# A change to a kernel

A Trainium2 kernel in raw Bass. Each change is traced through the code before it is run; then its result is given, and at the end why.

## The inputs

From the reference program:

~~~python
D_MODEL = 2048
BATCH = 1
SEQ = 512
DEPTH = 1
GLA_HEADS = 4
GLA_DK = 128
GLA_DV = 256
GLA_RANK = 16
GLA_GATE_NORM = 16.0
GLA_CHUNK = 64
SWA_HEADS = 16
SWA_KV_HEADS = 2
SWA_HEAD_DIM = 64
WINDOW = 128
ROPE_THETA = 10000.0
D_FF = 5632
CONV_WIDTH = 3
EPS = 1e-6
NEG_INF = -1e30
GLA_QK_W = GLA_HEADS * GLA_DK
GLA_V_W = GLA_HEADS * GLA_DV
SWA_Q_W = SWA_HEADS * SWA_HEAD_DIM
SWA_KV_W = SWA_KV_HEADS * SWA_HEAD_DIM
MIX_WIDTH = GLA_V_W + SWA_Q_W
IN_SPLITS = (GLA_QK_W, GLA_QK_W, GLA_V_W, GLA_V_W, GLA_RANK, SWA_Q_W, SWA_KV_W, SWA_KV_W)
IN_WIDTH = GLA_QK_W * 2 + GLA_V_W * 2 + GLA_RANK + SWA_Q_W + SWA_KV_W * 2
kernel_name = "hymba_gla_swa_sink_convffn"
_drawn_inputs = setup_inputs
def setup_inputs(seed: int = 0) -> dict:
    key = jax.random.key(seed)
    ks = jax.random.split(key, 18)
    f32 = jnp.float32
    def nrm(k, shape, scale):
        return jax.random.normal(k, shape, dtype=f32) * scale
    x = jax.random.normal(ks[0], (BATCH, SEQ, D_MODEL), dtype=f32)
    offset = jax.random.randint(ks[1], (BATCH, 1), 0, 1024, dtype=jnp.int32)
    positions = offset + jnp.arange(SEQ, dtype=jnp.int32)[None, :]
    return {
        "x": x,
        "positions": positions,
        "attn_norm": 1.0 + nrm(ks[2], (DEPTH, D_MODEL), 0.02),
        "w_in": nrm(ks[3], (DEPTH, D_MODEL, IN_WIDTH), D_MODEL ** -0.5),
        "w_a_up": nrm(ks[4], (DEPTH, GLA_RANK, GLA_QK_W), GLA_RANK ** -0.5),
        "b_a_up": nrm(ks[5], (DEPTH, GLA_QK_W), 0.1),
        "gla_norm": 1.0 + nrm(ks[6], (DEPTH, GLA_DV), 0.02),
        "sinks": nrm(ks[7], (DEPTH, SWA_HEADS), 0.5),
        "w_out": nrm(ks[8], (DEPTH, MIX_WIDTH, D_MODEL), MIX_WIDTH ** -0.5),
        "ffn_norm": 1.0 + nrm(ks[9], (DEPTH, D_MODEL), 0.02),
        "w_gate": nrm(ks[10], (DEPTH, D_MODEL, D_FF), D_MODEL ** -0.5),
        "w_up": nrm(ks[11], (DEPTH, D_MODEL, D_FF), D_MODEL ** -0.5),
        "conv_w": nrm(ks[12], (DEPTH, CONV_WIDTH, D_FF), CONV_WIDTH ** -0.5),
        "conv_b": nrm(ks[13], (DEPTH, D_FF), 0.01),
        "w_down": nrm(ks[14], (DEPTH, D_FF, D_MODEL), D_FF ** -0.5),
        "final_norm": 1.0 + nrm(ks[15], (D_MODEL,), 0.02),
    }
def setup_inputs(seed=0):
    import zlib
    import numpy as np
    out = dict(_drawn_inputs(seed))
    spreads = {}
    factors = {'attn_norm': 3.042,
     'b_a_up': 2.957,
     'gla_norm': 6.344,
     'sinks': 64.0,
     'ffn_norm': 3.981,
     'conv_b': 30.061,
     'final_norm': 7.564}
    for name, (base, spread) in spreads.items():
        noise = np.random.default_rng([zlib.crc32(name.encode()), seed]).standard_normal(out[name].shape)
        drawn = base * np.exp(spread * noise) if base else spread * noise
        out[name] = __import__('jax').numpy.asarray(drawn.astype(out[name].dtype))
    for name, factor in factors.items():
        out[name] = (out[name] * factor).astype(out[name].dtype)
    return out
~~~

## The kernel

This version passes the check below. Parts that the changes do not touch are left out, as marked.

~~~python
from contextlib import ExitStack
import numpy as np
import concourse.bass as bass
from concourse import mybir
F32 = mybir.dt.float32
F32R = mybir.dt.float32r
I32 = mybir.dt.int32
U32 = mybir.dt.uint32
ALU = mybir.AluOpType
ACT = mybir.ActivationFunctionType
AX = mybir.AxisListType
P = 128
SEQ, DM = 512, 2048
TT = SEQ // P
KT = DM // P
NW = 512
QC = 4
GH, DK, DV, RANK, CH = 4, 128, 256, 16, 64
NCH = SEQ // CH
SH, KVH, HD, WIN = 16, 2, 64, 128
# ... lines 21 to 25 left out
C_GA = 3072
C_SQ = C_GA + RANK
C_SK = C_SQ + SH * HD
SMALL = RANK + 2 * KVH * HD
Q_KQ = 4
Q_REST = Q_KQ + 8
Q_OUT = 36
# ... lines 33 to 37 left out
S_GLA = 72
S_KROPE = 84
S_QROPE = (97, 113)
S_SWA = 106
UNITS = KVH * TT * 4
R_ATTN, R_FFN, R_GN, R_BA, R_ALL = 0, 16, 32, 34, 38
TWO_PI = 6.283185307179586
TP1 = 6.28125
TP2 = float(np.float32(0.0019350051879882812))
TP3 = float(np.float32(TWO_PI - TP1 - TP2))
MAGIC = 12582912.0
PI_IN = 3.1415925
Y_ACT = 768
# ... lines 51 to 57 stand in the diff
    top = [(nc.sbuf_base + 63) // 64 * 64]
    def place(name, shape, dt=F32, at=None):
        size = 4 * int(np.prod(shape[1:]))
        off = top[0] if at is None else at
        if at is None:
            top[0] += (size + 31) // 32 * 32
        return nc.alloc_sbuf_tensor_at(name, shape, dt, offset=off), off
    raw, _ = place("raw", [P, 2, QC * NW])
    whi, _ = place("whi", [P, 2, QC * NW], F32R)
    wlo, _ = place("wlo", [P, 2, QC * NW], F32R)
    ahi, _ = place("actT_hi", [P, KT, SEQ], F32R)
    alo, _ = place("actT_lo", [P, KT, SEQ], F32R)
    hres, o_w = place("hres", [P, TT, DM])
    kq, _ = place("kq", [P, 8, SEQ], at=o_w)
    v, _ = place("v", [P, TT, GH * DV], at=o_w + 4 * 8 * SEQ)
    sq, o_q = place("sq", [P, 8, SEQ])
    hT_hi, _ = place("hT_hi", [P, 4, SEQ], F32R, at=o_q)
    hT_lo, _ = place("hT_lo", [P, 4, SEQ], F32R, at=o_q + 4 * 4 * SEQ)
    ident, _ = place("ident", [P, P])
    swa_mask, _ = place("swa_mask", [P, 2 * WIN])
    gla_mask, _ = place("gla_mask", [P, P])
    cosT, _ = place("cosT", [P, SEQ])
    sinT, _ = place("sinT", [P, SEQ])
    keep, _ = place("keep", [P, SEQ])
    pc, _ = place("param_cols", [P, R_ALL])
    cw, _ = place("conv_cols", [P, 4, FT])
    sink_b, _ = place("sink_b", [P, SH])
    nsink, _ = place("nsink", [P, SH])
    trig_sb, _ = place("trig_sb", [P, 2])
    mhalf, _ = place("mhalf", [P, TT])
    ones, _ = place("ones", [P, P])
    rB, _ = place("rstd_bcast", [P, SEQ])
    ss, _ = place("ss", [P, TT, 4])
    ms, _ = place("ms", [P, TT])
    rstd, _ = place("rstd", [P, TT])
# ... lines 93 to 98 stand in the diff
    g_ss, g_ms, g_rs = g_small[:, 16:18], g_small[:, 18:20], g_small[:, 20:22]
    s_small, _ = place("swa_small", [P, 3, 5, 2])
    rtmp, o_rt = place("rtmp", [P, SEQ])
    bc, o_g = place("bc", [P, SEQ])
    t1, _ = place("t1", [P, SEQ])
    t2, _ = place("t2", [P, SEQ])
    t3, _ = place("t3", [P, SEQ])
    kdT, _ = place("kdT", [P, 2, TT, DK])
    S, _ = place("S", [P, 2, DV])
    sT, _ = place("sT", [P, 2, P])
    on, _ = place("on", [P, 2, DV])
    prob, o_p = place("prob", [P, 3, 2, 2 * WIN])
    pT, _ = place("pT", [P, 2, 4, P], at=o_g + 4 * SEQ)
    assert top[0] <= nc.sbuf_usable_end, (top[0], nc.sbuf_usable_end)
    diag, _ = place("diag", [P, TT, P], at=o_g)
    junk, _ = place("junk", [P, 2, SEQ], at=o_g + 20 * SEQ)
    prow, _ = place("prow", [P, 3, P], at=o_g + 2048)
    ang, _ = place("ang", [P, SEQ], at=o_g + 4096)
    turns, _ = place("turns", [P, SEQ], at=o_g + 6144)
    posb, _ = place("posb", [P, SEQ], I32, at=o_g + 8192)
    kraw, _ = place("kraw", [P, SEQ], at=o_p)
    gsil, _ = place("gsil", [P, 4, SEQ], at=o_g + 16 * SEQ)
    conv, _ = place("conv", [P, 2, SEQ], at=o_g + 4 * SEQ)
    gate, _ = place("gate", [P, 2, SEQ], at=o_rt)
    sg, _ = place("sg", [P, 4, SEQ], at=o_g + 3 * 4 * SEQ)
    fgain, _ = place("fgain", [P, DM], at=o_g + 7 * 4 * SEQ)
    assert o_g + 11 * 4 * SEQ <= top[0]
    psA = ctx.enter_context(nc.psum_tensor("psA", [P, 4, 512], F32))
    psB = ctx.enter_context(nc.psum_tensor("psB", [P, 4, 512], F32))
    ps = (psA, psB)
    def sem(name):
        return ctx.enter_context(nc.semaphore(name))
    raw_loaded = [sem(f"raw_loaded{i}") for i in range(2)]
    hi_done, lo_done = sem("hi_done"), sem("lo_done")
    quad_used = sem("quad_used")
    x_loaded = [sem(f"x_loaded{n}") for n in range(4)]
    x_back = [sem(f"x_back{t}") for t in range(TT)]
    rows_loaded, small_loaded = sem("rows_loaded"), sem("small_loaded")
    ident_ready, masks_ready = sem("ident_ready"), sem("masks_ready")
    pool_step, setup_step = sem("pool_step"), sem("setup_step")
    rows_turned, cols_ready = sem("rows_turned"), sem("cols_ready")
# ... lines 140 to 145 stand in the diff
    u_turned, u_hi, u_lo = sem("u_turned"), sem("u_hi"), sem("u_lo")
    proj_done, proj_free = sem("proj_done"), sem("proj_free")
    z_done, z_abs, z_exp, z_ln, z_min, z_la = (sem(n) for n in ("z_done", "z_abs", "z_exp", "z_ln", "z_min", "z_la"))
    bcum, e_pos, e_neg, to_last, e_last, e_dec = (sem(n) for n in ("bcum", "e_pos", "e_neg", "to_last", "e_last", "e_dec"))
    q_e, k_d, k_e, kd_turned, kd_ready = (sem(n) for n in ("q_e", "k_d", "k_e", "kd_turned", "kd_ready"))
    st_done, st_ready, gla_mm, kv_done, s_ready = (sem(n) for n in ("st_done", "st_ready", "gla_mm", "kv_done", "s_ready"))
    o_done, o_sq, o_ms, o_rstd, o_norm, o_turned, o_ready = (
        sem(n) for n in ("o_done", "o_sq", "o_ms", "o_rstd", "o_norm", "o_turned", "o_ready"))
    rope_step, k_ready, q_ready = sem("rope_step"), sem("k_ready"), sem("q_ready")
    sc_done, mx_done, negm, sinkm, p_exp, sink_exp = (sem(n) for n in ("sc_done", "mx_done", "negm", "sinkm", "p_exp", "sink_exp"))
    den, rden, p_ready, p_turned, pT_ready, pv_done, so_ready = (
        sem(n) for n in ("den", "rden", "p_ready", "p_turned", "pT_ready", "pv_done", "so_ready"))
    gate_silu, gla_mixed = sem("gate_silu"), sem("gla_mixed")
    mix_hi, mix_lo = sem("mix_hi"), sem("mix_lo")
    bank_done, bank_free = sem("bank_done"), sem("bank_free")
    conv_in, conv_mid, silu_done, h_hi, h_lo = (sem(n) for n in ("conv_in", "conv_mid", "silu_done", "h_hi", "h_lo"))
    gain_loaded, y_ready, stored = sem("gain_loaded"), sem("y_ready"), sem("stored")
    w_in_r = w_in.rearrange("o (c p) n -> p (o c) n", p=P)
# ... lines 164 to 172 left out
    def quad(t, slot, width=NW):
        return t[:, slot, 0:QC * width].rearrange("p (c n) -> p c n", c=QC)
    def proj_full(eng, G, f):
        if f < 3:
            eng.wait_ge(proj_done, 2 + 3 * (G - 1) + f + 1)
        else:
            eng.wait_ge(quad_used, 4 * G + 4)
# ... lines 180 to 186 left out
    def _(sp):
        def load(q, src, slot, first=False):
            sp.lower_ap_dma(src)
            if not first:
                sp.wait_ge(lo_done, q - 1)
            sp.dma_start(quad(raw, slot), src).then_inc(raw_loaded[slot], 16)
        def load_narrow(q):
# ... lines 194 to 201 stand in the diff
                sp.dma_start(prow[R_ATTN:R_ATTN + 16, 0, :], attn_norm.rearrange("o (r c) -> (o r) c", c=P)).then_inc(rows_loaded, 16)
                sp.dma_start(prow[R_FFN:R_FFN + 16, 0, :], ffn_norm.rearrange("o (r c) -> (o r) c", c=P)).then_inc(rows_loaded, 16)
                sp.dma_start(prow[R_GN:R_GN + 2, 0, :], gla_norm.rearrange("o (r c) -> (o r) c", c=P)).then_inc(rows_loaded, 16)
                sp.dma_start(prow[R_BA:R_BA + 4, 0, :], b_a_up.rearrange("o (r c) -> (o r) c", c=P)).then_inc(rows_loaded, 16)
                for tap in range(3):
# ... lines 207 to 214 stand in the diff
                load(Q_KQ + 4 * i + j, w_in_r[:, QC * j:QC * j + QC, bass.ds(C_GK - NW * i, NW)], j % 2)
        for n, (col, _) in enumerate(groups):
            for j in range(4):
                load(Q_REST + 4 * n + j, w_in_r[:, QC * j:QC * j + QC, col:col + NW], j % 2)
        with sp.Fori(0, 4) as n:
            for j in range(4):
                kt = (8 + QC * j) % KT
                load(Q_OUT + 4 * n + j, w_out_r[:, kt:kt + QC, bass.ts(n, NW)], j % 2)
# ... lines 223 to 233 left out
        for n in range(4):
            load(Q_LAST + n, w_down_r[:, QC * (FB - 1):QC * FB, NW * n:NW * n + NW], n % 2)
        for t in range(TT):
            sp.wait_ge(y_ready, 2 * t + 2)
            sp.wait_ge(y_act, t + 1)
            sp.dma_start(out_r[:, t, :], hres[:, t, :]).then_inc(stored, 16)
        sp.wait_ge(stored, 16 * TT)
    @block.gpsimd
    def _(pool):
        steps = [0]
        def step(ins):
# ... lines 245 to 258 stand in the diff
                                pattern=[[1, 2 * WIN]], channel_multiplier=-1))
        pool.affine_select(out=swa_mask[:, :], in_=swa_mask[:, :], compare_op=ALU.is_ge, fill=NEG, base=WIN,
                           pattern=[[-1, 2 * WIN]], channel_multiplier=1).then_inc(masks_ready, 1)
        step(pool.memset(gla_mask[:, :], 1.0))
        step(pool.affine_select(out=gla_mask[:, :], in_=gla_mask[:, :], compare_op=ALU.is_ge, fill=0.0, base=0,
                                pattern=[[1, P]], channel_multiplier=-1))
        pool.memset(gla_mask[0:CH, CH:P], 0.0).then_inc(masks_ready, 1)
        pool.memset(sT[:, :, :], 0.0).then_inc(masks_ready, 1)
        step(pool.memset(keep[:, :], 1.0))
# ... lines 268 to 282 left out
        def scale_silu(b):
            for j in range(4):
                pool.wait_ge(silu_done, 4 * b + j + 1)
                pool.tensor_tensor(sg[:, j, :], sg[:, j, :], rB[:, :], ALU.mult).then_inc(silu_scaled, 1)
        pool.wait_ge(rb_ready, 2)
        scale_silu(0)
        with pool.Fori(1, FB) as b:
            scale_silu(b)
        pool.wait_ge(gain_loaded, 16)
        for n in range(3):
            for t in range(TT):
                pool.wait_ge(sq_sum, 32 + TT * n + t + 1)
                col = slice(NW * n, NW * n + NW)
                pool.tensor_tensor(hres[:, t, col], hres[:, t, col], fgain[:, col], ALU.mult).then_inc(hg_ready, 1)
        for t in range(TT):
            inverse_root(2 * TT + t, ms[:, t:t + 1], rstd[:, t:t + 1])
# ... lines 299 to 305 stand in the diff
        def square_sum(t, n, count, j):
            if not isinstance(count, int) or count >= 2:
                act.wait_ge(sq_sum, count - 1)
            act.activation(junk[:, j, :], hres[:, t, NW * n:NW * n + NW], ACT.Square,
                           accum_out=ss[:, t, n:n + 1]).then_inc(sq_sum, 1)
        def u_split_hi(r, ft):
            act.wait_ge(u_turned, KT * r + ft + 1)
            act.activation(ahi[:, (ft, (8 + ft) % KT)[r], :], psB[:, ft % 4, :], ACT.Copy,
                           scale=pc[:, (R_ATTN, R_FFN)[r] + ft:(R_ATTN, R_FFN)[r] + ft + 1]).then_inc(u_hi, 1)
        split_hi(0, 0, QC * SMALL, used=False)
        act.wait_ge(cols_ready, 2)
        for ft in range(KT):
            u_split_hi(0, ft)
# ... lines 319 to 332 stand in the diff
                act.activation(t1[:, :], psB[:, 0, :], ACT.Abs, bias=pc[:, R_BA + h:R_BA + h + 1]).then_inc(z_abs, 1)
                act.wait_ge(z_abs, h + 1)
# ... lines 335 to 341 stand in the diff
                last = bc[:, :].rearrange("p (n c) -> p n c", c=CH)[:, :, CH - 1:CH].rearrange("p n c -> p (n c)")
# ... lines 343 to 363 stand in the diff
            act.wait_ge(negm, u + 1)
            for e in range(2):
                act.activation(prob[:, u % 3, e, c0:], prob[:, u % 3, e, c0:], ACT.Exp,
                               bias=s_small[:, u % 3, 1, e:e + 1], scale=HD ** -0.5,
                               accum_out=s_small[:, u % 3, 3, e:e + 1]).then_inc(p_exp, 1)
            act.wait_ge(sinkm, u + 1)
            act.activation(s_small[:, u % 3, 2, :], s_small[:, u % 3, 2, :], ACT.Exp).then_inc(sink_exp, 1)
        def swa_pT(u):
# ... lines 372 to 375 left out
            act.activation(pT[:, u % 2, a:, :], psB[:, 2, :].rearrange("p (a q) -> p a q", q=P)[:, a:, :], ACT.Copy)\
               .then_inc(pT_ready, 1)
        def swa_out(u):
            _, n, tile = unit_of(u)
            act.wait_ge(pv_done, u + 1)
# ... lines 381 to 392 stand in the diff
                swa_pT(s - S_SWA - 2)
            if 0 <= s - S_SWA - 3 < UNITS:
                swa_out(s - S_SWA - 3)
        def gate_silu_part(g):
            for f in range(4 * g, 4 * g + 4):
# ... lines 398 to 419 stand in the diff
        def mix_tile(m):
            kt = (8 + m) % KT
            if kt >= 8:
                act.activation(ahi[:, kt, :], sq[:, kt - 8, :], ACT.Copy).then_inc(mix_hi, 1)
            else:
# ... lines 425 to 443 stand in the diff
                split_hi(Q_OUT + 13 + ft // 3, (1 + ft // 3) % 2)
        split_hi(Q_FFN + 1, 1)
        for ft in range(12, KT):
            u_split_hi(1, ft)
        for t in range(TT):
            square_sum(t, 3, 28 + t, t % 2)
        for j in range(2, 4):
            split_hi(Q_FFN + j, j % 2)
        def gate_in(b, j, g):
            act.wait_ge(bank_free, 4 * g + j + 1)
            if not isinstance(b, int) or b or j >= 2:
                act.wait_ge(silu_done, 4 * b + j - 1)
            act.activation(conv[:, j % 2, :], gate[:, j % 2, :], ACT.Identity, scale=cw[:, 2, bass.ds(4 * b + j, 1)],
                           bias=cw[:, 3, bass.ds(4 * b + j, 1)]).then_inc(conv_in, 1)
# ... lines 458 to 460 left out
        def gate_evac(b, g, first=False):
# ... lines 462 to 474 left out
        gate_evac(0, 4, first=True)
# ... lines 476 to 505 left out
    def _(dve):
        setups = [0]
        def step(ins):
            setups[0] += 1
            ins.then_inc(setup_step, 1)
            dve.wait_ge(setup_step, setups[0])
        def split_lo(q, slot, n=QC * NW):
            dve.wait_ge(hi_done, q + 1)
            dve.tensor_tensor(wlo[:, slot, 0:n], raw[:, slot, 0:n], whi[:, slot, 0:n].bitcast(F32), ALU.subtract)\
               .then_inc(lo_done, 1)
# ... lines 516 to 525 left out
        def u_split_lo(r, ft):
            g = (R_ATTN, R_FFN)[r] + ft
            dve.wait_ge(u_hi, KT * r + ft + 1)
            to = (ft, (8 + ft) % KT)[r]
            dve.scalar_tensor_tensor(out=alo[:, to, :], in0=psB[:, ft % 4, :], scalar=pc[:, g:g + 1],
                                     in1=ahi[:, to, :].bitcast(F32), op0=ALU.mult, op1=ALU.subtract).then_inc(u_lo, 1)
        def spread_rstd(r):
# ... lines 533 to 535 left out
            dve.tensor_copy(rB[:, :], psB[:, 0, :]).then_inc(rb_ready, 1)
        dve.wait_ge(rows_turned, 3)
        dve.tensor_copy(pc[:, :], psA[:, 0, 0:R_ALL]).then_inc(cols_ready, 1)
        dve.tensor_copy(cw[:, :, :], psA[:, 0, 64:64 + 4 * FT].rearrange("p (a f) -> p a f", a=4)).then_inc(cols_ready, 1)
        split_lo(0, 0, QC * SMALL)
# ... lines 541 to 562 stand in the diff
                dve.wait_ge(z_abs, h + 1)
# ... lines 564 to 581 stand in the diff
                dve.tensor_tensor(t3[:, :], t3[:, :], kh, ALU.mult).then_inc(k_d, 1)
                dve.wait_ge(e_neg, h + 1)
                dve.tensor_tensor(kh, kh, t2[:, :], ALU.mult).then_inc(k_e, 1)
        def gla_scores(m):
            dve.wait_ge(st_done, m + 1)
            if m >= 2:
                dve.wait_ge(gla_mm, m - 1)
            dve.copy_predicated(sT[:, m % 2, :], gla_mask[:, :].bitcast(U32), psB[:, 1, 0:P])\
               .then_inc(st_ready, 1)
        def gla_state(h, n):
            if n == 7:
                return
            kv = psB[:, 3, 0:DV]
            new = S[:, (n + 1) % 2, :]
            dve.wait_ge(kv_done, 7 * h + n + 1)
            if n == 0:
                if h >= 1:
                    dve.wait_ge(o_done, TT * h)
                dve.tensor_copy(new, kv).then_inc(s_ready, 1)
            else:
                dve.wait_ge(e_dec, h + 1)
                dve.wait_ge(s_ready, 7 * h + n)
                dve.scalar_tensor_tensor(out=new, in0=S[:, n % 2, :], scalar=dec[:, h % 2, n:n + 1], in1=kv,
                                         op0=ALU.mult, op1=ALU.add).then_inc(s_ready, 1)
        def gla_ms(m):
            dve.wait_ge(o_sq, m + 1)
            if m >= 2:
                dve.wait_ge(o_rstd, m - 1)
            dve.tensor_scalar(g_ms[:, m % 2:m % 2 + 1], g_ss[:, m % 2:m % 2 + 1], 1.0 / DV, EPS, ALU.mult, ALU.add).then_inc(o_ms, 1)
        def gla_out(m):
            h, c = m // TT, m % TT
            dve.wait_ge(o_turned, m + 1)
            for j in range(2):
                ins = dve.tensor_scalar(v[:, c, DV * h + P * j:DV * h + P * j + P], psB[:, 0, P * j:P * j + P],
                                        pc[:, R_GN + j:R_GN + j + 1], None, ALU.mult)
            ins.then_inc(o_ready, 1)
        rope_steps = [0]
        def rope(src, part):
            if part == 0:
                for a in range(0, P, 64):
                    dve.tensor_tensor(rtmp[a:a + 32, :], src[a + 32:a + 64, :], sinT[a + 32:a + 64, :], ALU.mult)
                    ins = dve.tensor_tensor(rtmp[a + 32:a + 64, :], src[a:a + 32, :], sinT[a:a + 32, :], ALU.mult)
# ... lines 624 to 631 left out
        def swa_max(u):
            i, n, tile = unit_of(u)
            c0 = 0 if n else WIN
            k = s_small[:, u % 3, :, :]
            dve.wait_ge(sc_done, u + 1)
            if u >= 3:
                dve.wait_ge(p_turned, u - 2)
            for e in range(2):
                dve.tensor_tensor_reduce(out=prob[:, u % 3, e, c0:], in0=psB[:, e, c0:256],
                                         in1=swa_mask[:, c0:], scale=1.0, scalar=-3e38, op0=ALU.add, op1=ALU.max,
                                         accum_out=k[:, 0, e:e + 1]).then_inc(mx_done, 1)
            dve.wait_ge(mx_done, 2 * u + 2)
            hs = slice(2 * tile, 2 * tile + 2)
            dve.scalar_tensor_tensor(out=k[:, 1, :], in0=k[:, 0, :], scalar=-HD ** -0.5, in1=nsink[:, hs],
                                     op0=ALU.mult, op1=ALU.min).then_inc(negm, 1)
            dve.wait_ge(negm, u + 1)
            dve.tensor_tensor(k[:, 2, :], sink_b[:, hs], k[:, 1, :], ALU.add).then_inc(sinkm, 1)
        def swa_norm(u):
            c0 = 0 if unit_of(u)[1] else WIN
            k = s_small[:, u % 3, :, :]
            dve.wait_ge(p_exp, 2 * u + 2)
            dve.wait_ge(sink_exp, u + 1)
            dve.tensor_tensor(k[:, 3, :], k[:, 3, :], k[:, 2, :], ALU.add).then_inc(den, 1)
            dve.wait_ge(den, u + 1)
            dve.reciprocal(k[:, 4, :], k[:, 3, :]).then_inc(rden, 1)
            dve.wait_ge(rden, u + 1)
            for e in range(2):
# ... lines 659 to 676 stand in the diff
                dve.wait_ge(trig_ready, 2)
                rope(kraw[:, :], 0)
            if k == 1:
                ins = rope(kraw[:, :], 1)
                rope_steps[0] += 1
# ... lines 682 to 687 left out
            for g in range(2):
                k = s - S_QROPE[g]
                if 0 <= k < 8:
                    f = 4 * g + k // 2
                    if k == 0:
                        dve.wait_ge(proj_free, pf_after(4 + g + 1))
                    if k % 2 == 0:
                        if f:
                            dve.wait_ge(q_ready, f)
# ... lines 697 to 724 stand in the diff
                dve.wait_ge(gla_mixed, f + 1)
            else:
                dve.wait_ge(o_turned, GH * TT)
            dve.tensor_tensor(gsil[:, f, :], psA[:, f, :], rB[:, :], ALU.mult).then_inc(g_scaled, 1)
        def mix_gate(f):
            dve.wait_ge(gate_silu, f + 1)
            tile = v[:, :, P * f:P * f + P]
            dve.tensor_tensor(tile, tile, gsil[:, f % 4, :].rearrange("p (t c) -> p t c", t=TT), ALU.mult).then_inc(gla_mixed, 1)
# ... lines 733 to 751 stand in the diff
            dve.wait_ge(mix_hi, m + 1)
            if kt >= 8:
                dve.tensor_tensor(alo[:, kt, :], sq[:, kt - 8, :], ahi[:, kt, :].bitcast(F32), ALU.subtract).then_inc(mix_lo, 1)
            else:
                dve.tensor_tensor(alo[:, kt, :].rearrange("p (t c) -> p t c", t=TT), v[:, :, P * kt:P * kt + P],
                                  ahi[:, kt, :].bitcast(F32).rearrange("p (t c) -> p t c", t=TT), ALU.subtract).then_inc(mix_lo, 1)
        mix_tile(0)
        mix_tile(1)
        gate_scale(1, 0)
        gate_scale(1, 1)
        mix_tile(2)
# ... lines 763 to 781 stand in the diff
                split_lo(Q_OUT + 13 + ft // 3, (1 + ft // 3) % 2)
        for t in range(TT):
            add_h(t, slice(3 * NW, DM), 3, Q_OUT + 15, 0)
        split_lo(Q_FFN + 1, 1)
        for ft in range(12, KT):
# ... lines 787 to 789 left out
        split_lo(Q_FFN + 2, 0)
        spread_rstd(1)
        split_lo(Q_FFN + 3, 1)
        def gate_evac(b, g, q_last):
            def scale(j):
# ... lines 795 to 859 left out
    def _(pe):
        def three(dst, a, b, first, last):
            pe.matmul(dst, a[0], b[0], start=first, stop=False, skip_group_check=True)
            pe.matmul(dst, a[0], b[1], start=False, stop=False, skip_group_check=True)
            return pe.matmul(dst, a[1], b[0], start=False, stop=last, skip_group_check=True)
        def weights(slot, c, a, n, width=NW):
            return tuple(quad(w, slot, width)[:, c, a:a + n] for w in (whi, wlo))
        def acts(k, a=0, n=SEQ):
            return ahi[:, k, a:a + n], alo[:, k, a:a + n]
# ... lines 869 to 888 left out
        pe.wait_ge(ident_ready, 2)
        pe.wait_ge(rows_loaded, 16 * 8)
        pe.transpose(psA[:, 0, 0:R_ALL], prow[0:R_ALL, 0, :], ident[0:R_ALL, 0:R_ALL]).then_inc(rows_turned, 1)
        for m in range(2):
            pe.transpose(psA[:, 0, 64 + 88 * m:64 + 88 * m + 88], prow[0:88, 1 + m, :], ident[0:88, 0:88]).then_inc(rows_turned, 1)
        for ft in range(4):
            turn_u(0, ft)
        pe.wait_ge(cols_ready, 2)
        for k in range(KT):
            q, c = k // QC, k % QC
            if c == 0:
# ... lines 900 to 919 stand in the diff
                for c in range(QC):
                    n = QC * j + c
                    k, first, last = kts[n], n == 0, n == KT - 1
                    if ready:
                        ready(n)
                    for f in range(4):
                        if first and free:
                            free(f)
                        if kind == "token":
# ... lines 929 to 931 left out
                        if last and f < 3:
                            ins.then_inc(done, 1)
                    if c == QC - 1:
                        ins.then_inc(quad_used, 1)
                    if extras:
                        extras(4 * (q0 + j) + c)
        def turns_before(s):
            return max(0, (s - (S_GLA + 3) + 1) // 2)
        def gla_prep(h, k, s):
# ... lines 941 to 947 stand in the diff
                        pe.wait_ge(o_ready, turns_before(s))
                pe.matmul(psB[:, 0, :], wau[:, DK * h:DK * h + DK], alow[:, :], start=True, stop=True).then_inc(z_done, 1)
            if k == 4:
                pe.wait_ge(k_d, h + 1)
                if turns_before(s):
                    pe.wait_ge(o_ready, turns_before(s))
                for t in range(TT):
                    ins = pe.transpose(psB[:, 0, DK * t:DK * t + DK], t3[:, P * t:P * t + P], ident[:, :])
                ins.then_inc(kd_turned, 1)
        def gla_scores(m):
            h, c = m // TT, m % TT
            pe.wait_ge(k_e, h + 1)
            pe.wait_ge(q_e, h + 1)
            if m == 0:
                pe.wait_ge(masks_ready, 4)
            if m >= 1:
                pe.wait_ge(st_ready, m)
            pe.matmul(psB[:, 1, 0:P], kq[:, h, P * c:P * c + P], kq[:, 4 + h, P * c:P * c + P],
                      start=True, stop=True).then_inc(st_done, 1)
        def gla_step(h, n):
# ... lines 968 to 983 left out
            if n < 7:
# ... lines 985 to 987 left out
                rows = slice(CH * b, CH * b + CH)
# ... lines 989 to 999 left out
        def swa_scores(u):
# ... lines 1001 to 1010 left out
            for e in range(2):
                rows = slice(HD * e, HD * e + HD)
# ... lines 1013 to 1057 left out
        for n, (_, kind) in enumerate(groups):
# ... lines 1059 to 1111 left out
def kernel(**inputs):
# ... lines 1113 to 1123 left out
    part = _np.arange(P)
# ... lines 1125 to 1132 left out
~~~

## The check

Each version is built for the chip and then run in the instruction-level simulator with its race detector on. The run must end, and the outputs must be finite and agree with the reference within bounds. A version can fail by a data race, a semaphore race, a deadlock, NaN or inf, wrong values, a read of memory that it has not written, or a refusal by the build. The simulator fills memory that was never written with NaN and refuses most reads of bytes that still belong to an earlier tile. The race detector takes semaphore waits and drains, with what follows from them, as order. Queue order serves between TensorE's matmuls and transposes, except in the row-tile case below; on another engine it does not order a compute instruction's write after an earlier compute instruction's read, whatever the distance. It also counts as data races, when nothing orders them, two engines on one PSUM bank and 32-partition quadrant, reads included; two matmuls from different row tiles of one tiling mode into one bank and quadrant; and two Pool instructions in which different Q7 cores both read or both write the same 16 partitions, the cores being counted from each operand's start partition. A wait on an engine's compute instruction covers its earlier compute instructions. Most reads of SBUF or PSUM bytes last written under another tensor's name are refused, padding included.

## Change 1, to the kernel above

~~~diff
--- before.py
+++ after.py
@@ -51,7 +51,7 @@
 def unit_of(u):
     return u // 16, (u % 16) // 4, 4 * (u // 16) + u % 4
 def loaded(q):
-    return 16 * (q // 2 + 1) + (16 * min(q // 2 + 1, 2) if isinstance(q, int) else 0)
+    return 16 * (q // 2 + 1) + 32 * min(q // 2 + 1, 2)
 def build(nc, x, positions, attn_norm, w_in, w_a_up, b_a_up, gla_norm, sinks, w_out, ffn_norm,
           w_gate, w_up, conv_w, conv_b, w_down, final_norm, trig, out):
     ctx = ExitStack()
@@ -93,6 +93,7 @@
     kdup, _ = place("kdup", [P, KVH, SEQ])
     sv, _ = place("sv", [P, TT, KVH * HD])
     alow, _ = place("a_lowT", [RANK, SEQ])
+    atok, _ = place("a_low", [P, TT, RANK])
     wau, _ = place("w_a_up_sb", [RANK, GH * DK])
     g_small, _ = place("gla_small", [P, 8 + 8 + 2 + 2 + 2])
     dec = g_small[:, 0:16].rearrange("p (a n) -> p a n", a=2)
@@ -140,6 +141,7 @@
     sin_in, sin_out, trig_ready = sem("sin_in"), sem("sin_out"), sem("trig_ready")
     sq_sum, ms_step, ms_ready = sem("sq_sum"), sem("ms_step"), sem("ms_ready")
     rstd_ready, diag_ready = sem("rstd_ready"), sem("diag_ready")
+    a_ready, a_turned, alow_ready = sem("a_ready"), sem("a_turned"), sem("alow_ready")
     rb_done, rb_ready = sem("rb_done"), sem("rb_ready")
     silu_scaled, conv_done = sem("silu_scaled"), sem("conv_done")
     g_scaled, hg_ready, y_act = sem("g_scaled"), sem("hg_ready"), sem("y_act")
@@ -194,8 +196,9 @@
             if q >= 2:
                 sp.wait_ge(lo_done, q - 1)
             dst = quad(raw, q % 2, SMALL)
-            sp.dma_start(dst[:, :, 0:RANK], w_in_r[:, QC * q:QC * q + QC, C_GA:C_GA + RANK]).then_inc(raw_loaded[q % 2], 16)
-            sp.dma_start(dst[:, :, RANK:SMALL], w_in_r[:, QC * q:QC * q + QC, C_SK:C_SK + SMALL - RANK]).then_inc(raw_loaded[q % 2], 16)
+            rows = w_in_r[:, QC * q:QC * q + QC, :]
+            for to, col, n in ((0, C_SK, P), (P, C_GA, RANK), (P + RANK, C_SK + P, P)):
+                sp.dma_start(dst[:, :, to:to + n], rows[:, :, col:col + n]).then_inc(raw_loaded[q % 2], 16)
         for n in range(4):
             sp.dma_start(hres[:, :, NW * n:NW * n + NW], x_r[:, :, NW * n:NW * n + NW]).then_inc(x_loaded[n], 16)
             if n == 0:
@@ -207,8 +210,9 @@
                     sp.dma_start(prow[44 * (tap % 2):44 * (tap % 2) + 44, 1 + tap // 2, :],
                                  conv_w[0, tap, :].rearrange("(r c) -> r c", c=P)).then_inc(rows_loaded, 16)
                 sp.dma_start(prow[44:88, 2, :], conv_b.rearrange("o (r c) -> (o r) c", c=P)).then_inc(rows_loaded, 16)
-                load_narrow(0)
-        for q in range(1, Q_KQ):
+            if n < 2:
+                load_narrow(n)
+        for q in range(2, Q_KQ):
             load_narrow(q)
         with sp.Fori(0, 2) as i:
             for j in range(4):
@@ -245,14 +249,14 @@
             steps[0] += 1
             ins.then_inc(pool_step, 1)
             pool.wait_ge(pool_step, steps[0])
+        step(pool.memset(ident[:, :], 0.0))
+        pool.affine_select(out=ident[:, :], in_=ident[:, :], compare_op=ALU.not_equal, fill=1.0, base=0,
+                           pattern=[[-1, P]], channel_multiplier=1).then_inc(ident_ready, 1)
+        pool.memset(ones[:, :], 1.0).then_inc(ident_ready, 1)
         pool.dma_start(trig_sb[:, :], trig).then_inc(small_loaded, 16)
         pool.dma_start(posb[:, :], positions.partition_broadcast(P).rearrange("p o s -> p (o s)")).then_inc(small_loaded, 16)
         pool.dma_start(sink_b[:, :], sinks.partition_broadcast(P).rearrange("p o s -> p (o s)")).then_inc(small_loaded, 16)
         pool.dma_start(wau[:, :], w_a_up.rearrange("o r n -> (o r) n")).then_inc(small_loaded, 16)
-        step(pool.memset(ident[:, :], 0.0))
-        pool.affine_select(out=ident[:, :], in_=ident[:, :], compare_op=ALU.not_equal, fill=1.0, base=0,
-                           pattern=[[-1, P]], channel_multiplier=1).then_inc(ident_ready, 1)
-        pool.memset(ones[:, :], 1.0).then_inc(ident_ready, 1)
         step(pool.memset(mhalf[:, :], -0.5))
         step(pool.memset(swa_mask[:, :], 0.0))
         step(pool.affine_select(out=swa_mask[:, :], in_=swa_mask[:, :], compare_op=ALU.is_gt, fill=NEG, base=0,
@@ -299,7 +303,7 @@
     @block.scalar
     def _(act):
         def split_hi(q, slot, n=QC * NW, used=True):
-            act.wait_ge(raw_loaded[slot], loaded(q) if isinstance(q, int) else 8 * (q - slot) + 48)
+            act.wait_ge(raw_loaded[slot], loaded(q) if isinstance(q, int) else 8 * (q - slot) + 80)
             if used:
                 act.wait_ge(quad_used, q - 1)
             act.activation(whi[:, slot, 0:n], raw[:, slot, 0:n], ACT.Copy).then_inc(hi_done, 1)
@@ -319,14 +323,10 @@
             if ft % 4 == 0:
                 act.wait_ge(x_loaded[ft // 4], 16)
             square_sum(ft % 4, ft // 4, ft, ft % 2)
-            if ft == 1:
+            if ft == 3:
                 split_hi(1, 1, QC * SMALL, used=False)
             if ft in (8, 12):
                 split_hi(ft // 4, ft // 4 % 2, QC * SMALL)
-        act.wait_ge(small_loaded, 64)
-        act.wait_ge(sin_in, 1)
-        act.activation(sinT[:, :], ang[:, :], ACT.Sin, scale=trig_sb[:, 1:2]).then_inc(sin_out, 1)
-        act.activation(cosT[:, :], ang[:, :], ACT.Sin, scale=0.5).then_inc(sin_out, 1)
         def gla_prep(h, k):
             if k == 0:
                 act.wait_ge(z_done, h + 1)
@@ -335,7 +335,7 @@
                 act.activation(t1[:, :], t1[:, :], ACT.Exp, scale=-1.0).then_inc(z_exp, 1)
                 act.wait_ge(z_exp, h + 1)
                 act.activation(t1[:, :], t1[:, :], ACT.Ln, bias=1.0).then_inc(z_ln, 1)
-            if k == 1:
+            if k == 2:
                 act.wait_ge(bcum, h + 1)
                 act.activation(t1[:, :], bc[:, :], ACT.Exp, scale=1.0 / 16).then_inc(e_pos, 1)
                 act.activation(t2[:, :], bc[:, :], ACT.Exp, scale=-1.0 / 16).then_inc(e_neg, 1)
@@ -343,21 +343,22 @@
                 if h >= 2:
                     act.wait_ge(s_ready, 7 * (h - 1))
                 act.activation(dec[:, h % 2, :], last, ACT.Exp, scale=1.0 / 16).then_inc(e_dec, 1)
+            if k == 3:
                 act.wait_ge(to_last, h + 1)
                 act.activation(t3[:, :], t3[:, :], ACT.Exp, scale=1.0 / 16).then_inc(e_last, 1)
             if k == 4:
                 act.wait_ge(kd_turned, h + 1)
                 act.activation(kdT[:, h % 2, :, :], psB[:, 0, :].rearrange("p (t d) -> p t d", d=DK), ACT.Copy)\
                    .then_inc(kd_ready, 1)
-        def gla_norm_out(m):
-            src = psB[:, 2, 0:DV]
+        def gla_square(m):
             act.wait_ge(o_done, m + 1)
             if m >= 2:
                 act.wait_ge(o_turned, m - 1)
                 act.wait_ge(o_ms, m - 1)
-            act.activation(on[:, m % 2, :], src, ACT.Square, accum_out=g_ss[:, m % 2:m % 2 + 1]).then_inc(o_sq, 1)
+            act.activation(on[:, m % 2, :], psB[:, 2, 0:DV], ACT.Square, accum_out=g_ss[:, m % 2:m % 2 + 1]).then_inc(o_sq, 1)
+        def gla_norm_out(m):
             act.wait_ge(o_rstd, m + 1)
-            act.activation(on[:, m % 2, :], src, ACT.Copy, scale=g_rs[:, m % 2:m % 2 + 1]).then_inc(o_norm, 1)
+            act.activation(on[:, m % 2, :], psB[:, 2, 0:DV], ACT.Copy, scale=g_rs[:, m % 2:m % 2 + 1]).then_inc(o_norm, 1)
         def swa_exp(u):
             w = unit_of(u)[1] > 0
             c0 = 0 if w else WIN
@@ -381,12 +382,13 @@
             act.activation(sq[:, tile, P * n:P * n + P], psB[:, 3, 0:P], ACT.Copy)\
                .then_inc(so_ready, 1)
         def extras(s):
+            m = s - S_GLA
+            if 0 <= m < 8 * GH and m % 2 == 1:
+                gla_square(m // 2)
+                gla_norm_out(m // 2)
             for h in range(GH):
                 if 0 <= s - (S_PREP + 8 * h) < 8:
                     gla_prep(h, s - (S_PREP + 8 * h))
-            m = s - S_GLA
-            if 0 <= m < 8 * GH and m % 2 == 1:
-                gla_norm_out(m // 2)
             if 0 <= s - S_SWA < UNITS:
                 swa_exp(s - S_SWA)
             if 0 <= s - S_SWA - 2 < UNITS:
@@ -398,22 +400,28 @@
                 act.wait_ge(g_scaled, f + 1)
                 act.activation(gsil[:, f % 4, :], gsil[:, f % 4, :], ACT.Silu).then_inc(gate_silu, 1)
         split_hi(4, 0)
+        split_hi(5, 1)
+        act.wait_ge(small_loaded, 64)
+        act.wait_ge(sin_in, 1)
+        act.activation(sinT[:, :], ang[:, :], ACT.Sin, scale=trig_sb[:, 1:2]).then_inc(sin_out, 1)
+        act.activation(cosT[:, :], ang[:, :], ACT.Sin, scale=0.5).then_inc(sin_out, 1)
         with act.Fori(0, 2) as i:
-            for j in range(4):
+            for j in range(1, 5):
                 split_hi(Q_KQ + 1 + 4 * i + j, (j + 1) % 2)
         for n, (_, kind) in enumerate(groups):
             for j in range(4):
                 q = Q_REST + 4 * n + j
-                if q + 1 < Q_OUT:
+                if Q_REST < q < Q_OUT - 1:
                     split_hi(q + 1, (j + 1) % 2)
                 for s in range(4 * q, 4 * q + 4):
+                    if s == 4 * Q_REST + 16 * n + 15 and kind == "v":
+                        for f in range(4):
+                            proj_full(act, 3 + n, f)
+                            act.activation(v[:, f, NW * n:NW * n + NW], psA[:, f, :], ACT.Copy, scale=rstd[:, f:f + 1])\
+                               .then_inc(proj_free, 1)
                     extras(s)
                 if n == 5 and j == 0:
                     gate_silu_part(0)
-            if kind == "v":
-                for f in range(4):
-                    proj_full(act, 3 + n, f)
-                    act.activation(v[:, f, NW * n:NW * n + NW], psA[:, f, :], ACT.Copy, scale=rstd[:, f:f + 1]).then_inc(proj_free, 1)
         split_hi(Q_OUT, 0)
         act.wait_ge(quad_used, Q_OUT)
         act.wait_ge(so_ready, UNITS)
@@ -425,19 +433,24 @@
                 act.wait_ge(gla_mixed, kt + 1)
                 act.activation(ahi[:, kt, :].rearrange("p (t c) -> p t c", t=TT), v[:, :, P * kt:P * kt + P], ACT.Copy)\
                    .then_inc(mix_hi, 1)
-        for m in range(4):
+        for m in range(KT):
+            if m == 4:
+                gate_silu_part(1)
             mix_tile(m)
-        gate_silu_part(1)
-        for m in range(4, KT):
-            mix_tile(m)
-        with act.Fori(0, 3) as n:
+            if m % 4 == 3:
+                split_hi(Q_OUT + m // 4 + 1, (m // 4 + 1) % 2)
+        def h_square(n, t):
+            act.wait_ge(bank_free, 4 * n + t + 1)
+            act.wait_ge(sq_sum, 16 + 4 * n + t - 1)
+            act.activation(junk[:, t % 2, :], hres[:, t, bass.ts(n, NW)], ACT.Square,
+                           accum_out=ss[:, t, bass.ds(n, 1)]).then_inc(sq_sum, 1)
+        for t in range(TT):
+            h_square(0, t)
+        with act.Fori(1, 3) as n:
             for j in range(4):
                 split_hi(Q_OUT + 1 + 4 * n + j, (j + 1) % 2)
             for t in range(TT):
-                act.wait_ge(bank_free, 4 * n + t + 1)
-                act.wait_ge(sq_sum, 16 + 4 * n + t - 1)
-                act.activation(junk[:, t % 2, :], hres[:, t, bass.ts(n, NW)], ACT.Square,
-                               accum_out=ss[:, t, bass.ds(n, 1)]).then_inc(sq_sum, 1)
+                h_square(n, t)
         for ft in range(12):
             u_split_hi(1, ft)
             if ft % 3 == 1:
@@ -541,22 +554,14 @@
         dve.wait_ge(cols_ready, 2)
         for ft in range(KT):
             u_split_lo(0, ft)
-            if ft == 1:
+            if ft == 3:
                 split_lo(1, 1, QC * SMALL)
             if ft in (8, 12):
                 split_lo(ft // 4, ft // 4 % 2, QC * SMALL)
+        split_lo(4, 0)
         for t in range(TT):
             mean_square(0, t, 12 + t + 1)
         spread_rstd(0)
-        dve.wait_ge(small_loaded, 64)
-        step(dve.tensor_scalar(ang[:, :], posb[:, :], trig_sb[:, 0:1], None, ALU.mult))
-        step(dve.tensor_scalar(turns[:, :], ang[:, :], 1.0 / TWO_PI, MAGIC, ALU.mult, ALU.add))
-        step(dve.tensor_scalar(turns[:, :], turns[:, :], -MAGIC, None, ALU.add))
-        for part in (TP1, TP2, TP3):
-            step(dve.scalar_tensor_tensor(out=ang[:, :], in0=turns[:, :], scalar=-part, in1=ang[:, :],
-                                          op0=ALU.mult, op1=ALU.add))
-        dve.tensor_scalar(ang[:, :], ang[:, :], PI_IN, -PI_IN, ALU.min, ALU.max).then_inc(sin_in, 1)
-        dve.tensor_scalar(nsink[:, :], sink_b[:, :], -1.0, None, ALU.mult).then_inc(trig_ready, 1)
         def gla_prep(h, k):
             kh, qh = kq[:, h, :], kq[:, 4 + h, :]
             if k == 0:
@@ -564,18 +569,20 @@
                 if h >= 1:
                     dve.wait_ge(e_neg, h)
                 dve.tensor_scalar(t2[:, :], psB[:, 0, :], pc[:, R_BA + h:R_BA + h + 1], 0.0, ALU.add, ALU.min).then_inc(z_min, 1)
+            if k == 1:
                 dve.wait_ge(z_min, h + 1)
                 dve.wait_ge(z_ln, h + 1)
                 dve.tensor_tensor(t2[:, :], t2[:, :], t1[:, :], ALU.subtract).then_inc(z_la, 1)
                 dve.wait_ge(z_la, h + 1)
                 dve.tensor_tensor_scan(bc[:, :], keep[:, :], t2[:, :], 0.0, ALU.mult, ALU.add).then_inc(bcum, 1)
-            if k == 1:
+            if k == 2:
                 dve.wait_ge(bcum, h + 1)
                 if h >= 1:
                     dve.wait_ge(kd_turned, h)
                 b3 = bc[:, :].rearrange("p (n c) -> p n c", c=CH)
                 dve.tensor_tensor(t3[:, :].rearrange("p (n c) -> p n c", c=CH),
                                   b3[:, :, CH - 1:CH].broadcast_to([P, NCH, CH]), b3, ALU.subtract).then_inc(to_last, 1)
+            if k == 3:
                 dve.wait_ge(e_pos, h + 1)
                 dve.scalar_tensor_tensor(out=qh, in0=qh, scalar=DK ** -0.5, in1=t1[:, :], op0=ALU.mult, op1=ALU.mult).then_inc(q_e, 1)
                 dve.wait_ge(e_last, h + 1)
@@ -659,18 +666,22 @@
                 ins = dve.tensor_scalar(prob[:, u % 3, e, c0:], prob[:, u % 3, e, c0:], k[:, 4, e:e + 1], None, ALU.mult)
             ins.then_inc(p_ready, 1)
         def extras(s):
+            if 0 <= s - S_SWA - 1 < UNITS:
+                swa_norm(s - S_SWA - 1)
+            m = s - S_GLA
+            if 0 <= m < 8 * GH:
+                gla_state(m // 8, m % 8)
+            if -1 <= m < 8 * GH - 1 and m % 2 == 1:
+                gla_scores((m + 1) // 2)
+            if 0 <= m < 8 * GH and m % 2 == 1:
+                gla_ms(m // 2)
+            if 0 <= m - 2 < 8 * GH and m % 2 == 1:
+                gla_out((m - 2) // 2)
+            if 0 <= s - S_SWA < UNITS:
+                swa_max(s - S_SWA)
             for h in range(GH):
                 if 0 <= s - (S_PREP + 8 * h) < 8:
                     gla_prep(h, s - (S_PREP + 8 * h))
-            m = s - S_GLA
-            if -1 <= m < 8 * GH - 1 and m % 2 == 1:
-                gla_scores((m + 1) // 2)
-            if 0 <= m < 8 * GH:
-                gla_state(m // 8, m % 8)
-                if m % 2 == 1:
-                    gla_ms(m // 2)
-            if 0 <= m - 2 < 8 * GH and m % 2 == 1:
-                gla_out((m - 2) // 2)
             k = s - S_KROPE
             if k == 0:
                 dve.wait_ge(proj_free, 1)
@@ -697,28 +708,38 @@
                         rope(sq[:, f, :], 0)
                     else:
                         rope(sq[:, f, :], 1).then_inc(q_ready, 1)
-            if 0 <= s - S_SWA < UNITS:
-                swa_max(s - S_SWA)
-                swa_norm(s - S_SWA)
-        split_lo(4, 0)
         proj_full(dve, 0, 0)
         dve.tensor_tensor(kraw[:, :], psA[:, 0, :], rB[:, :], ALU.mult).then_inc(proj_free, 1)
-        proj_full(dve, 0, 1)
-        dve.tensor_tensor(sv[:, :, :], psA[:, 1, :].rearrange("p (t n) -> p t n", t=TT),
-                          rstd[:, :].rearrange("p (t o) -> p t o", o=1).broadcast_to([P, TT, P]), ALU.mult).then_inc(proj_free, 1)
-        proj_full(dve, 0, 3)
-        dve.tensor_tensor(alow[:, :], psA[0:RANK, 2, :], rB[0:RANK, :], ALU.mult).then_inc(proj_free, 1)
+        for m in range(2):
+            proj_full(dve, 0, (1, 3)[m])
+            both = psA[:, 1 + m, 0:2 * (RANK + P)].rearrange("p (t n) -> p t n", t=2)
+            r = rstd[:, 2 * m:2 * m + 2].rearrange("p (t o) -> p t o", o=1)
+            dve.tensor_tensor(atok[:, 2 * m:2 * m + 2, :], both[:, :, 0:RANK], r.broadcast_to([P, 2, RANK]), ALU.mult).then_inc(a_ready, 1)
+            dve.tensor_tensor(sv[:, 2 * m:2 * m + 2, :], both[:, :, RANK:], r.broadcast_to([P, 2, P]), ALU.mult).then_inc(proj_free, 1)
+        split_lo(5, 1)
+        dve.wait_ge(a_turned, 1)
+        dve.tensor_copy(alow[:, :], psB[0:RANK, 1, :]).then_inc(alow_ready, 1)
+        dve.wait_ge(small_loaded, 64)
+        step(dve.tensor_scalar(ang[:, :], posb[:, :], trig_sb[:, 0:1], None, ALU.mult))
+        step(dve.tensor_scalar(turns[:, :], ang[:, :], 1.0 / TWO_PI, MAGIC, ALU.mult, ALU.add))
+        step(dve.tensor_scalar(turns[:, :], turns[:, :], -MAGIC, None, ALU.add))
+        for part in (TP1, TP2, TP3):
+            step(dve.scalar_tensor_tensor(out=ang[:, :], in0=turns[:, :], scalar=-part, in1=ang[:, :],
+                                          op0=ALU.mult, op1=ALU.add))
+        dve.tensor_scalar(ang[:, :], ang[:, :], PI_IN, -PI_IN, ALU.min, ALU.max).then_inc(sin_in, 1)
+        dve.tensor_scalar(nsink[:, :], sink_b[:, :], -1.0, None, ALU.mult).then_inc(trig_ready, 1)
         dve.wait_ge(sin_out, 2)
         step(dve.scalar_tensor_tensor(out=cosT[:, :], in0=cosT[:, :], scalar=-2.0, in1=cosT[:, :],
                                       op0=ALU.mult, op1=ALU.mult))
         dve.tensor_scalar(cosT[:, :], cosT[:, :], 1.0, None, ALU.add).then_inc(trig_ready, 1)
         with dve.Fori(0, 2) as i:
-            for j in range(4):
+            for j in range(1, 4):
                 split_lo(Q_KQ + 1 + 4 * i + j, (j + 1) % 2)
             for f in range(4):
                 proj_full(dve, i + 1, f)
                 dve.tensor_tensor(kq[:, bass.ds(4 * i + f, 1), :].rearrange("p a s -> p (a s)"), psA[:, f, :], rB[:, :],
                                   ALU.mult).then_inc(proj_free, 1)
+            split_lo(Q_KQ + 5 + 4 * i, 1)
         def gate_scale(g, f):
             proj_full(dve, 7 + g, f)
             if g:
@@ -733,19 +754,20 @@
         for n, (_, kind) in enumerate(groups):
             for j in range(4):
                 q = Q_REST + 4 * n + j
-                if q + 1 < Q_OUT:
+                if Q_REST < q < Q_OUT - 1:
                     split_lo(q + 1, (j + 1) % 2)
                 if n == 5 and j == 1:
                     for f in range(4):
                         mix_gate(f)
                 for s in range(4 * q, 4 * q + 4):
+                    if s == 4 * Q_REST + 16 * n + 15:
+                        for f in range(4):
+                            if kind == "sq":
+                                proj_full(dve, 3 + n, f)
+                                dve.tensor_tensor(sq[:, 4 * (n - 2) + f, :], psA[:, f, :], rB[:, :], ALU.mult).then_inc(proj_free, 1)
+                            elif n == 4:
+                                gate_scale(0, f)
                     extras(s)
-            for f in range(4):
-                if kind == "sq":
-                    proj_full(dve, 3 + n, f)
-                    dve.tensor_tensor(sq[:, 4 * (n - 2) + f, :], psA[:, f, :], rB[:, :], ALU.mult).then_inc(proj_free, 1)
-                elif n == 4:
-                    gate_scale(0, f)
         split_lo(Q_OUT, 0)
         def mix_tile(m):
             kt = (8 + m) % KT
@@ -763,19 +785,25 @@
         gate_scale(1, 2)
         gate_scale(1, 3)
         mix_tile(3)
+        split_lo(Q_OUT + 1, 1)
         for m in range(4, KT):
             if m < 8:
                 mix_gate(m)
             mix_tile(m)
+            if m % 4 == 3:
+                split_lo(Q_OUT + m // 4 + 1, (m // 4 + 1) % 2)
         def add_h(t, col, g, q_last, b):
             bank_full(dve, g, t, q_last)
             dve.tensor_tensor(hres[:, t, col], hres[:, t, col], ps[b][:, t, :], ALU.add).then_inc(bank_free, 1)
-        with dve.Fori(0, 3) as n:
-            for j in range(4):
-                split_lo(Q_OUT + 1 + 4 * n + j, (j + 1) % 2)
+        def add_group(n):
             for t in range(TT):
                 dve.wait_ge(x_back[t], 16)
                 add_h(t, bass.ts(n, NW), n, Q_OUT + 4 * n + 3, 1)
+        add_group(0)
+        with dve.Fori(1, 3) as n:
+            for j in range(4):
+                split_lo(Q_OUT + 1 + 4 * n + j, (j + 1) % 2)
+            add_group(n)
         for ft in range(12):
             u_split_lo(1, ft)
             if ft % 3 == 1:
@@ -900,20 +928,24 @@
                 pe.wait_ge(lo_done, q + 1)
             pe.wait_ge(u_lo, k + 1)
             first, last = k == 0, k == KT - 1
-            ins = three(psA[:, 0, :], weights(q % 2, c, RANK, P, SMALL), acts(k), first, last)
+            ins = three(psA[:, 0, :], weights(q % 2, c, 0, P, SMALL), acts(k), first, last)
             if last:
                 ins.then_inc(proj_done, 1)
             for t in range(TT):
-                ins = three(psA[:, 1, P * t:P * t + P], acts(k, P * t, P), weights(q % 2, c, RANK + P, P, SMALL),
-                            first and t == 0, last)
-            if last:
-                ins.then_inc(proj_done, 1)
-            ins = three(psA[:, 2, :], weights(q % 2, c, 0, P, SMALL), acts(k), first, last)
+                n = (RANK + P) * (t % 2)
+                ins = three(psA[:, 1 + t // 2, n:n + RANK + P], acts(k, P * t, P), weights(q % 2, c, P, RANK + P, SMALL),
+                            first and t % 2 == 0, last)
+                if last and t == 1:
+                    ins.then_inc(proj_done, 1)
             if c == QC - 1:
                 ins.then_inc(quad_used, 1)
             if k + 4 < KT:
                 turn_u(0, k + 4)
         spread_rstd(0)
+        pe.wait_ge(a_ready, 2)
+        for t in range(TT):
+            ins = pe.matmul(psB[0:RANK, 1, P * t:P * t + P], atok[:, t, :], ident[:, :], start=True, stop=True)
+        ins.then_inc(a_turned, 1)
         def group(q0, bank, kind, done, free=None, extras=None, ready=None, kts=range(KT)):
             for j in range(4):
                 pe.wait_ge(lo_done, q0 + j + 1)
@@ -941,7 +973,7 @@
             if k == 0:
                 if h == 0:
                     pe.wait_ge(rb_ready, 1)
-                    pe.wait_ge(proj_free, 3)
+                    pe.wait_ge(alow_ready, 1)
                 else:
                     pe.wait_ge(kd_ready, h)
                     if turns_before(s):
~~~

### Trace

**1. Hunks in order.**
- `loaded`: 32 per narrow quad replaces 16.
- `atok` is added (256 bytes); semaphores `a_ready`, `a_turned`, `alow_ready`.
- `load_narrow`: three DMAs per quad with a new column order; quad 1 loads earlier.
- Pool: the `ident`/`ones` set-up moves ahead of the small DMAs.
- ACT: constant 80; `split_hi(1)` at ft 3; the sines move; `gla_prep` is spread over k 0, 2, 3, 4; `gla_square` is split out; `extras` is reordered; the `v` evacuation moves before the last `extras`; output splits are interleaved with `mix_tile`; group 0 is peeled.
- DVE: matching moves; `swa_norm` a step later; the trig block later; `atok`/`sv` from psA banks 1 and 2; `alow` from psB bank 1.
- PE: token-major narrow projection, four small matmuls, `alow_ready` wait.

**2. Load counts.** Slot 0 holds quads 0, 2, 4. The narrow DMAs give 48 each: `loaded(0)`=16+32=48, `loaded(2)`=32+64=96, and q=4 gives 48+64=112=96+16. In the loop, q=9 in slot 1 waits 8·8+80=144; quads 1, 3 give 96 and 5, 7, 9 give 48, total 144. For q=37: 16·19+64=368=96+17·16. Could a later quad's DMA meet an earlier wait? Quad q is issued behind `lo_done >= q-1`, so quad q-2 was already consumed.

**3. Space.** Bytes per partition: raw/whi/wlo 49152; ahi/alo 65536; hres 32768; sq 16384; ident through rstd 11936; kdup 4096, sv 2048, alow 2048, atok 256, wau 2048, g_small 96, s_small 128; rtmp 2048; bc through prob 23552. The sum is 212096, against 208 KiB = 212992 from the Trainium skill's SBUF page. That leaves 896 for `nc.sbuf_base` and alignment. The base is not printed, so a small risk stays here. The overlay assert holds: 22528 <= 23552.

**4. Narrow layout.** Columns 0–127 are keys, 128–143 the rank, 144–271 values (`C_SK + P`). PE uses `weights(q % 2, c, 0, P, SMALL)` and `P, RANK + P`: 144 wide. Two token tiles fill 288 of 512 columns in bank `1 + t // 2`. `first and t % 2 == 0` clears each bank's written bits once; the t=1 tile then finds them clear and overwrites, as the PSUM page states. DVE reads `[:, :, 0:RANK]` and `[:, :, RANK:]`, which matches.

**5. Narrow evacuation.** `proj_full(dve, 0, 0)` waits only for 0. Is psA complete? DVE has passed `spread_rstd(0)`, whose copy of psB needs PE's spread matmul, queued after every narrow matmul; a wait covers earlier ones. `proj_free` gains 1+2=3 as before, and each `sv` increment follows its bank's `atok` read, so bank release still matches.

**6. `alow` path.** PE waits `a_ready` 2, after both `atok` writes. Each matmul yields `atok[:, t, :].T`, 16×128, in psB bank 1, start and stop set, nothing accumulating. Old readers of that bank were `u_split_hi/lo`; DVE's `a_ready` comes after them, and its `u_lo` waited on `u_hi`. DVE copies after `a_turned`, and PE's projection waits `alow_ready`. No cycle: DVE signals `a_ready` before waiting.

**7. Who now guards `wau`?** Formerly `proj_free >= 3` came after DVE's `wait_ge(small_loaded, 64)`; `alow_ready` now precedes that wait. But ACT and DVE run `extras` only from step 4·Q_REST=48, and PE's steps there follow `lo_done >= 13`. DVE issues `split_lo(12)` after its `small_loaded` wait, in the same program. The load is ordered through `lo_done`. S_PREP is left out, but a step below 48 would not have ACT or DVE partners.

**8. Trig later.** `ang`, `turns`, `posb` overlay t2, t3, kdT. First overwriters are `gla_prep` at step 48 or later; DVE waits `sin_out` 2 before the KQ loop. `posb` spans 8192–10240 from o_g and junk starts at 10240, so the bytes survive under their names.

**9. Split order.** DVE: 0,1,2,3,4,5, then 6,7,8, evacuate G=1, 9; 10,11,12, evacuate G=2, 13; then 14 at q=13 up to 35 at q=34, then 36. ACT: the same sequence. G=1 covers quads 4–7, all split before its evacuation; quad 9 waits only until that evacuation, whose inputs are done. ACT `split_hi(9)` needs `quad_used` 8, quad 7. For the sines, ACT waits `sin_in` behind `split_hi(5)`; DVE's preceding `split_lo(5)` needs just that.

**10. `gla_prep`.** ACT k=0 gives `z_ln`; DVE k=1 scans; ACT k=2 waits `bcum`; DVE k=2 gives `to_last`; ACT k=3 gives `e_last`; DVE k=3 consumes. Does the next head's scan overwrite `bc` too soon? DVE's own read is closed by its `e_last` wait, ACT's by the following `z_ln`. `t1` is rewritten after `z_done`, behind `kd_ready` and hence `k_d`. On an odd step such as 75, if k=3 falls there, ACT's `gla_norm_out` precedes `e_last`; it needs `gla_ms`, which DVE now issues before `gla_prep`. No circular wait appears.

**11. Reordered `extras`.** `gla_state` waits `kv_done`, `gla_scores` waits `st_done`; neither PE result needs the other in the same step on the printed waits. `swa_norm(u)` runs at S_SWA+u+1, ahead of ACT's `swa_pT(u)` at +2; PE's transpose step is left out. Prob slot reuse keeps `wait_ge(p_turned, u - 2)`, which also covers the statistics through `p_ready`. The last norm falls at 138, inside 143.

**12. Moved evacuations.** At s=63, 79, 95, 111, 127 the wait is on PE's group end; PE increments `quad_used` before `extras(s)`, so ACT or DVE waiting first cannot starve it. Ropes start at 97 and 113, after 95 and 111.

**13. Output group 0.** ACT/DVE split 37, 38, 39, 40 after m=3, 7, 11, 15. Split 38 needs quad 36 used, which needs tiles 0–3; 39 needs tiles 4–7; 40 needs tiles 8–11; all precede. `gate_silu_part(1)` comes before m=4, and DVE finishes `gate_scale(1, 3)` before `split_lo(37)`. The loop then takes 41–48, and the tail starts at 49. `sq_sum` ends at 28.

**14. Weighing.** No certain fault emerges. The riskiest new access is PE's read of `wau`, closed by `pe.wait_ge(lo_done, q0 + j + 1)` behind DVE's `small_loaded` wait. What remains is the unseen PE step of the probability transposes, and the 896-byte margin. The forecast is a pass.

Verdict before the run: it passes the check (chance of passing: 80 in 100).

### Result

The version failed with a data race.

~~~text
RaceCondition: Single-core race (core 0)
READ(rstd_bcast_73) without proper synchronization with prior op WRITE(rstd_bcast_73) which is DVE instruction #36, but this READ is only synchronized with DVE instructions through #35.
Prior Instruction I-1869 : DVE TensorCopy wait:S[rb_done]>=1 out=[dt.float32@rstd_bcast_73_set:[[512, 128], [1, 512]]] in=[dt.float32@psB_set:[[2048, 128], [1, 512]]]  update:S[rb_ready]++1
Current Instruction I-1871 : DVE TensorTensor wait:S[proj_done]>=0 out=[dt.float32@kraw_101_set:[[512, 128], [1, 512]]] in=[dt.float32@psA_set:[[2048, 128], [1, 512]], dt.float32@rstd_bcast_73_set:[[512, 128], [1, 512]]] op=AluOpType.mult  update:S[proj_free]++1
~~~

## Trying a fix

The message names two DVE instructions: I-1869, number 36, the copy into rstd_bcast inside spread_rstd(0), which increments rb_ready; and I-1871, the kraw product, which reads rB but is ordered only after DVE instructions through 35. Its wait is proj_done >= 0, since proj_full(dve, 0, 0) asks for 2 - 3 + 0 + 1, and it counts nothing. Queue order does not make the copy's write visible to the next DVE read. Previously the trig block stood between them, and the setup_step waits made by its step calls covered the earlier copy. Moving that block below the narrow evacuation removed this cover. The repair must wait for rb_ready >= 1 before the first DVE read of rB. Placed before kraw, it also covers the later products that read this first copy of rB, and the block can stay late.

~~~diff
--- before.py
+++ after.py
@@ -709,4 +709,5 @@
                     else:
                         rope(sq[:, f, :], 1).then_inc(q_ready, 1)
+        dve.wait_ge(rb_ready, 1)
         proj_full(dve, 0, 0)
         dve.tensor_tensor(kraw[:, :], psA[:, 0, :], rB[:, :], ALU.mult).then_inc(proj_free, 1)
~~~

The copy itself raises rb_ready to 1, so DVE's wait depends only on an instruction already queued and cannot starve. No increment, count or tile changes, and the second rb_ready increment is ordered after this wait. The kq products inherit the order, while rstd was likely already waited for inside spread_rstd. The main risk is a second fault that this early stop hid, in the spread-out gla_prep, the later swa_norm or the left-out PE steps. Chance of passing: 81 in 100.

The patched version passed the check.

The pass confirms that the missing order on `rB` was the fault and that no second one stood behind it in the simulator; the patched version was not run on a chip. The patch cures the fault: the wait counts the copy that writes `rB`. It gives up nothing of the change, since the trigonometry block stays late. The later `rB` products need no wait of their own, and no other printed place needs mending.

## Why change 1 failed

The rule is in the check text and on the Trainium skill's VectorE page: queue order on DVE does not make a write visible to the next read there. Before the change, each `step(...)` between the copy and the product waited for a DVE instruction later than the copy, and such a wait covers earlier ones.

The outputs could be wrong on hardware too. The skill page measured stale reads of a tile's tail by the next DVE instruction without a semaphore or an intervening DVE op. Neither is here, and all operands start at partition 0, so the page's held rule does not apply. This fp32 pair itself was not run on a chip.

The trace in hindsight. Step 5 stopped short. It saw that "`proj_full(dve, 0, 0)` waits only for 0" and then asked of this product's inputs only whether psA was complete. Its answer, that DVE has passed `spread_rstd(0)`, holds for psA, because the copy's wait on `rb_done` is enough there. But the step never examined the other operand, `rB[:, :]`, which that copy writes and which needs the copy's completion.

Step 8 took up the moved trigonometry block but checked only overlays and the sine waits. It did not list the `setup_step` waits that left with it. Step 7 did ask what replaced the block's `small_loaded` wait, but only for `wau`.

Recounted, the load counts of step 2 and the 212096 bytes of step 3 hold. Step 14's claim that no certain fault emerges is false, and the risk it ranked highest was already closed.

To carry over. When a block moves out from between a write and a read of the same tile on one engine other than TensorE, list every wait in it, unrelated `setup_step` waits included. Then check that an explicit drain of that engine remains between the write and the read, or that some remaining wait before the read has a threshold that can only be reached once the writer is done. Such a wait may count the writer, a later compute instruction of the same engine, or another engine's instruction that is itself ordered after one of these.
